# A change to a kernel

A Trainium2 kernel in raw Bass for eight cores. Each change is traced through the code before it is run; then its result is given, and at the end why.

## The inputs

From the reference program:

~~~python
D_MODEL = 1024
BATCH = 1
SEQ = 1024
DEPTH = 1
CHUNK = 64
PLE_DIM = 256
EPS = 1e-6
ATT_HEADS = 16
ATT_KV_HEADS = 4
ATT_HEAD_DIM = 64
WINDOW = 128
WINDOW_CHUNKS = WINDOW // CHUNK
REL_BUCKETS = 32
REL_MAX_DIST = 128
SSM_D_INNER = 2 * D_MODEL
SSM_HEAD_DIM = 64
SSM_HEADS = SSM_D_INNER // SSM_HEAD_DIM
SSM_GROUPS = 4
SSM_STATE = 128
SSM_CONV = 4
SSM_CONV_DIM = SSM_D_INNER + 2 * SSM_GROUPS * SSM_STATE
PEER_HEADS = 8
PEER_N_KEYS = 128
PEER_EXPERTS = PEER_N_KEYS * PEER_N_KEYS
PEER_TOPK = 16
PEER_QUERY_DIM = 256
PEER_HALF = PEER_QUERY_DIM // 2
PEER_TOKEN_BLOCK = 128
ATT_Q_W = ATT_HEADS * ATT_HEAD_DIM
ATT_KV_W = ATT_KV_HEADS * ATT_HEAD_DIM
IN_SPLITS = (ATT_Q_W, ATT_KV_W, ATT_KV_W, SSM_D_INNER, SSM_CONV_DIM, SSM_HEADS, D_MODEL, D_MODEL)
IN_WIDTH = sum(IN_SPLITS)
kernel_name = "hybrid_swa_ssd_peer_block"
~~~

The reference program's inputs, by name, type and shape, before any split over the cores:

~~~text
x: float32 [1, 1024, 1024]
p: float32 [1, 1, 1024, 256]
norm_mix_g: float32 [1, 1024]
w_in: float32 [1, 1024, 8736]
q_norm_g: float32 [1, 64]
k_norm_g: float32 [1, 64]
attn_sinks: float32 [1, 16]
rel_bias: float32 [32, 16]
conv_w: float32 [1, 4, 3072]
conv_b: float32 [1, 3072]
dt_bias: float32 [1, 32]
a_log: float32 [1, 32]
d_skip: float32 [1, 32]
ssm_norm_g: float32 [1, 2048]
w_o_attn: float32 [1, 1024, 1024]
w_o_ssm: float32 [1, 2048, 1024]
w_out: float32 [1, 1024, 1024]
norm_ffn_g: float32 [1, 1024]
w_peer_q: float32 [1, 1024, 2048]
peer_sub_keys: float32 [1, 8, 2, 128, 128]
peer_u: float32 [1, 16384, 1024]
peer_v: float32 [1, 16384, 1024]
norm_ple_g: float32 [1, 1024]
w_ple_gate: float32 [1, 1024, 1024]
w_ple: float32 [1, 256, 1024]
~~~

## The kernel

This version passes the check below. Parts that the changes do not touch are left out, as marked.

~~~python
import concourse.bass as bass
import concourse.mybir as mybir
from concourse.bass_utils import run_bass_kernel_spmd
from contextlib import ExitStack
import numpy as np
F32 = mybir.dt.float32
F32R = mybir.dt.float32r
U32 = mybir.dt.uint32
ACT = mybir.ActivationFunctionType
ALU = mybir.AluOpType
AX = mybir.AxisListType
CORES = 8
P = 128
T = 1024
HALF = 512
D = 1024
KD = D // P
BLOCKS = T // P
OWN = BLOCKS - 1
EPS = 1e-6
GROUPS = 4
SSM_HEADS = 32
# ... lines 23 to 41 left out
        self.engine, self.semaphore, self.count = engine, semaphore, 0
# ... lines 43 to 52 left out
def flat(ap):
    return ap.rearrange("p a b -> p (a b)")
class Constants:
    def __init__(self, nc, ctx):
        self.identity, self.later, self.upto, self.ones = (
            ctx.enter_context(nc.sbuf_tensor("const_" + what, [P, P], F32))[:] for what in ("identity", "later", "upto", "ones"))
class Stream:
    PLACES = 4
    def __init__(self, nc, ctx):
        with nc.sbuf_tensor("split_input", [P, 2, KD, T], F32R) as split_input:
# ... lines 63 to 70 left out
    def load(self, engine, weights, c):
        engine.dma_start(flat(self.place(c)), weights[c * P:(c + 1) * P, :]).then_inc(self.arrived[c % self.PLACES], 16)
# ... lines 73 to 76 left out
    def tile(self, c, t, k):
        at = t * D + k * P
        return self.place(c)[:, at // HALF, at % HALF:at % HALF + P]
Q_HEADS, KV_HEADS, HEAD_DIM = 16, 4, 64
HEADS_PER_KV = Q_HEADS // KV_HEADS
HEAD_ORDER = (0, 2, 1, 3)
HALO = 64
KEYS_SEEN = HALO + P
REL_COUNT = KEYS_SEEN + P - 1
REL_BUCKETS = 32
TILES = [("b", 0), ("b", 1), ("b", 2), ("c", 0), ("c", 1), ("b", 3), ("c", 2), ("c", 3)] + [("x", j) for j in range(X_TILES)]
X_AT = 2 * GROUPS
CONV_TILES = len(TILES)
SPLIT = [n for n, (kind, _) in enumerate(TILES) if kind != "c"]
# ... lines 91 to 94 left out
TURN_B = {2: (0, 1), 5: (2,), X_AT: (5,)}
SPLIT_BEHIND = {0: 2, 1: 5, 4: X_AT} | {n - 2: n for n in range(X_AT + 1, CONV_TILES)}
def prefix_phase(nc, a, const, stream, banks, halo_h, rstd_col, y_own, bias, rel_row_dram):
    name = "prefix"
    ctx = Phase(nc)
    with ctx:
        def sb(what, shape, dt=F32):
            return ctx.enter_context(nc.sbuf_tensor(f"{name}_{what}", shape, dt))
        def ps(what, shape):
            return ctx.enter_context(nc.psum_tensor(f"{name}_{what}", shape, F32))
        def sem(what):
            return ctx.semaphore(f"{name}_{what}")
        two = range(2)
        DEPTH = 4
        h_hi, h_lo = stream.split_input[:, 0, :, :], stream.split_input[:, 1, :, :]
        staging = sb("staging", [P, DEPTH, T])
        decay = staging[:, 0:2, :].rearrange("p b (h t) -> p b h t", h=HEADS_PER_GROUP)
# ... lines 112 to 123 stand in the diff
        rstd = sb("rstd", [P, T])
        padded = sb("padded", [P, T + TAPS - 1])
        square_sum = padded[:, 0:T]
# ... lines 127 to 134 stand in the diff
        onehot, rel_row = flat(causal_cb[0:REL_BUCKETS, :, :])[:, 0:REL_COUNT], flat(c_own[0:Q_HEADS, :, :])[:, 0:REL_COUNT]
        state = sb("state", [P, 2, HALF])
        from_state = sb("from_state", [P, HALF])
        skip = sb("skip", [P, 2, P])
        valid = sb("valid", [P, BLOCKS])
        dt_bias, rate, d_skip = (sb(what, [P, SSM_HEADS]) for what in ("dt_bias", "rate", "d_skip"))
        dt = sb("dt", [P, BLOCKS, SSM_HEADS])
        work = [sb(f"work{k}", [P, BLOCKS, SSM_HEADS]) for k in range(4)]
        step = sb("step", [P, BLOCKS, SSM_HEADS])
        after = sb("after", [P, OWN, SSM_HEADS])
        weight = sb("weight", [P, BLOCKS, SSM_HEADS])
        grown = sb("grown", [P, SSM_HEADS])
        odd_banks = ps("odd_banks", [P, 2, HALF])
        turn = ps("turn", [P, 2, HALF])
        small = ps("small", [P, HALF])
        sums = ps("sums", [P, 4, P])
        turn_blocks = turn[:, :, :].rearrange("p a (c k) -> p (a c) k", k=P)
        raw_in = [sem(f"raw_in{b}") for b in range(RAW)]
        a_in = [sem(f"a_in{b}") for b in range(DEPTH)]
        (gain_in, small_in, wdt_in, taps_in, high, low, product, evacuated, convolved, silued, turned, b_kept, skipped,
         a_high, a_low, squared, added, summed, inverted, rooted, root_made, root_spread, rstd_ready, chain,
# ... lines 156 to 162 stand in the diff
                "root_made", "root_spread", "rstd_ready", "chain", "wdt_high", "wdt_split", "dt_made", "dt_rows_ready",
# ... lines 164 to 178 stand in the diff
        @block.sync
        def _(sp):
            def load(n):
                sp.dma_start(w_raw[:, n % RAW, :], a["w_xbc"][n * P:(n + 1) * P, :]).then_inc(raw_in[n % RAW], 16)
            load(0)
            for k in range(KD):
                if k >= DEPTH:
                    sp.wait_ge(a_low, k - DEPTH + 1)
                    sp.wait_ge(squared, k - DEPTH + 1)
                    sp.wait_ge(halo_made, k - DEPTH + 1)
# ... lines 189 to 191 left out
                if k == 1:
                    sp.dma_start(flat(wdt_raw[:]), a["w_dt"]).then_inc(wdt_in, 16)
# ... lines 194 to 200 left out
            sp.wait_ge(rest_used, 1)
# ... lines 202 to 204 left out
                stream.load(sp, a["w_stream"], c)
        @block.gpsimd
        def _(pool):
# ... lines 208 to 215 stand in the diff
                pool.wait_ge(a_in[k % DEPTH], 16 * (k // DEPTH + 1))
                pool.tensor_scalar(halo_h[:, k, :], staging[:, k % DEPTH, T - HALO_COLS:], gain[:, k:k + 1], None,
                                   ALU.mult).then_inc(halo_made, 1)
                if k == 1:
                    pool.dma_start(taps[:], a["conv"]).then_inc(taps_in, 16)
                    for dst, what in ((dt_bias, "dt_bias"), (rate, "a_log"), (d_skip, "d_skip")):
                        pool.dma_start(dst[:], a[what].partition_broadcast(P)).then_inc(small_in, 16)
                    pool.dma_start(valid[:], a["valid"]).then_inc(small_in, 16)
            pool.wait_ge(row_ready, 1)
# ... lines 225 to 234 stand in the diff
            pool.wait_ge(small_in, 64)
            pool.wait_ge(dt_acted, 1)
            link(pool.tensor_scalar(one_more, small_exp, 1.0, None, ALU.add))
# ... lines 238 to 241 left out
            pool.sem_inc(rounded_ready, 1)
# ... lines 243 to 245 left out
            pool.wait_ge(rounded_inverted, 1)
# ... lines 247 to 250 left out
            link(pool.tensor_tensor(dt[:], dt[:], valid[:].unsqueeze(2).to_broadcast(STEPS), ALU.mult))
# ... lines 252 to 258 left out
        def _(pe):
# ... lines 260 to 270 left out
            def multiply_last():
# ... lines 272 to 276 left out
                mm.then_inc(rest_used, 1)
# ... lines 278 to 302 left out
            def sum_squares():
                pe.wait_ge(added, KD - 1)
                for c in range(BLOCKS):
                    mm = pe.matmul(turn[:, 0, c:c + 1], square_sum[:, c * P:(c + 1) * P], const.ones[:, 0:1],
                                   start=True, stop=True)
                mm.then_inc(summed, 1)
            def spread_root():
                pe.wait_ge(root_made, 1)
                for half in two:
                    mm = pe.matmul(turn[:, half, :], const.ones,
                                   diagonal[:, 4 * half:4 * half + 4, :].rearrange("p a b -> p (a b)"),
                                   start=True, stop=True)
                mm.then_inc(root_spread, 1)
            def multiply_dt():
                pe.wait_ge(wdt_split, 1)
# ... lines 318 to 327 stand in the diff
                if is_c(n):
                    pe.wait_ge(raw_in[n % RAW], 16 * (n // RAW + 1))
                    pe.wait_ge(halo_made, KD)
# ... lines 331 to 334 left out
                    return
                pe.wait_ge(low, order(n) + 1)
                for k in range(KD):
# ... lines 338 to 348 stand in the diff
                mm.then_inc(turned, 1)
# ... lines 350 to 357 stand in the diff
                earlier = OWN * SSM_HEADS
                pe.matmul(small[:, 0:earlier], const.later, flat(step[:, 0:OWN, :]), start=True, stop=False)
                pe.matmul(small[:, 0:earlier], const.ones, flat(after[:]), start=False, stop=True)
                pe.matmul(small[:, earlier:earlier + SSM_HEADS], const.upto, step[:, OWN, :],
                          start=True, stop=True).then_inc(steps_summed, 1)
            def multiply_cb():
                pe.wait_ge(silued, X_AT)
                for g in range(GROUPS):
                    mm = pe.matmul(sums[:, g, :], b_own[:, g, :], c_own[:, g, :], start=True, stop=True)
                mm.then_inc(cb_made, 1)
            def segments(g, r):
# ... lines 369 to 376 left out
                pe.matmul(small[:, :], const.later, steps_in[:, 4 * r:4 * r + 4, :].rearrange("p a b -> p (a b)"),
                          start=True, stop=True).then_inc(segments_made, 1)
            def sum_tile(j):
# ... lines 380 to 385 left out
                for c in range(OWN):
                    pe.matmul(sums[:, slot, :], b_nat[:, c, g, :], x_scaled[:, j % 2, c, :],
                                   start=(c == 0), stop=(c == OWN - 1))
                pe.wait_ge(decay_ready, 2 * g + 2)
                for h in two:
                    mm = pe.matmul(sums[:, 2 + slot, 64 * h:64 * h + 64],
# ... lines 392 to 394 left out
            def read_state(g):
                pe.wait_ge(state_kept, TILES_PER_GROUP * (g + 1))
                pe.wait_ge(segments_read, min(2 * g + 4, 2 * GROUPS))
                pe.matmul(small[:, :], c_own[:, g, :], state[:, g % 2, :], start=True, stop=True).then_inc(off_made, 1)
            def raise_clock():
                pe.wait_ge(ones_made, 1)
                for _ in range(WARM_UP):
                    pe.matmul(turn[:, 0, 0:P], const.ones, const.ones, start=True, stop=True)
# ... lines 403 to 421 stand in the diff
                elif n == CONV_TILES - 1:
                    multiply_last()
                elif n == CONV_TILES:
                    keys_and_values(0)
                elif n == CONV_TILES + 1:
# ... lines 427 to 431 left out
                if X_AT <= n - 1 < CONV_TILES:
                    turn_tile(n - 1)
                if n == X_AT:
                    sum_steps()
                    multiply_cb()
                if X_AT <= n - 2 < CONV_TILES:
                    sum_tile(n - 2 - X_AT)
                g, r = divmod(n - X_AT, TILES_PER_GROUP)
# ... lines 440 to 445 left out
        def _(act):
            def split(n):
# ... lines 448 to 450 left out
                act.activation(w_hi[:, order(n) % 2, :], w_raw[:, n % RAW, :], ACT.Copy).then_inc(high, 1)
            def start():
                split(0)
                act.wait_ge(gain_in, 16)
                for k in range(KD):
                    act.wait_ge(a_in[k % DEPTH], 16 * (k // DEPTH + 1))
                    part, g = staging[:, k % DEPTH, :], gain[:, k:k + 1]
                    act.activation(h_hi[:, k, :], part, ACT.Copy, scale=g).then_inc(a_high, 1)
                    if k >= 3:
                        act.wait_ge(added, k - 2)
                    act.activation(square_sum if k == 0 else square[:, k % 2, :], part, ACT.Square).then_inc(squared, 1)
# ... lines 462 to 478 stand in the diff
                    act.activation(c_own[:, TILES[n][1], :], conv[:, n % 3, 0:P], ACT.Silu).then_inc(silued, 1)
                    return
                tile = conv[:, n % 3, :]
                if n >= X_AT:
                    act.activation(tile, tile, ACT.Silu).then_inc(silued, 1)
                    return
                act.activation(tile, tile, ACT.Silu).then_inc(silued, 1)
                act.wait_ge(silued, n + 1)
                act.activation(b_own[:, TILES[n][1], :], tile[:, OWN * P:], ACT.Copy)
            def keep_b(n):
                act.wait_ge(turned, order(n) + 1)
                act.activation(b_nat[:, :, TILES[n][1], :], turn_blocks[:, 0:OWN, :], ACT.Copy).then_inc(b_kept, 1)
# ... lines 491 to 498 left out
            def decays():
                act.wait_ge(steps_summed, 1)
                act.activation(flat(weight[:, 0:OWN, :]), small[:, 0:OWN * SSM_HEADS], ACT.Exp)
                act.activation(grown[:], small[:, OWN * SSM_HEADS:BLOCKS * SSM_HEADS], ACT.Exp).then_inc(decays_out, 1)
            def segment_decays(g, r):
# ... lines 504 to 508 left out
                act.activation(decay[:, g % 2, 4 * r:4 * r + 4, :], small[:, :].rearrange("p (h t) -> p h t", h=4),
                               ACT.Exp).then_inc(segments_read, 1)
            def keep_state(j):
                g, k = divmod(j, TILES_PER_GROUP)
                act.wait_ge(within_made, j + 1)
                if k == 0 and g >= 2:
# ... lines 515 to 521 stand in the diff
                for b in TURN_B.get(n, ()):
                    keep_b(b)
                if n == X_AT:
                    decays()
# ... lines 526 to 531 left out
                g, r = divmod(n - X_AT, TILES_PER_GROUP)
                if 0 <= g < GROUPS and r < 2:
                    segment_decays(g, r)
                if X_AT <= n - 2 < CONV_TILES:
                    keep_state(n - 2 - X_AT)
        @block.vector
        def _(dve):
            link = Links(dve, chain)
            def split(n):
                dve.wait_ge(high, order(n) + 1)
                dve.tensor_tensor(w_lo[:, order(n) % 2, :], w_raw[:, n % RAW, :], w_hi[:, order(n) % 2, :].bitcast(F32),
                                  ALU.subtract).then_inc(low, 1)
            def split_input():
                dve.wait_ge(gain_in, 16)
                for k in range(KD):
                    dve.wait_ge(a_high, k + 1)
                    dve.scalar_tensor_tensor(out=h_lo[:, k, :], in0=staging[:, k % DEPTH, :], scalar=gain[:, k:k + 1],
                                             in1=h_hi[:, k, :].bitcast(F32), op0=ALU.mult, op1=ALU.subtract
                                             ).then_inc(a_low, 1)
                    if k >= 1:
# ... lines 552 to 554 left out
                        dve.tensor_tensor(square_sum, square_sum, square[:, k % 2, :], ALU.add).then_inc(added, 1)
# ... lines 556 to 559 left out
            def norm():
# ... lines 561 to 566 left out
                dve.wait_ge(const_in, 80)
                dve.tensor_tensor(diagonal, const.identity.unsqueeze(1).to_broadcast(shape),
                                  rstd_col[:].unsqueeze(2).to_broadcast(shape), ALU.mult).then_inc(root_made, 1)
            def evacuate(n):
# ... lines 571 to 573 left out
                link(dve.tensor_tensor(place, bank(n)[:, 0:cols], rstd[:, T - cols:], ALU.mult))
                dve.sem_inc(evacuated, 1)
            def convolve(n):
# ... lines 577 to 591 left out
                                                   op0=ALU.mult, op1=ALU.add)
                    if k < TAPS - 2:
                        link(ins)
                ins.then_inc(convolved, 1)
# ... lines 596 to 603 stand in the diff
                dve.wait_ge(dt_turned, 1)
                link(dve.tensor_tensor(raw_dt, small[:, 0:BLOCKS * SSM_HEADS].rearrange("p (c h) -> p c h", h=SSM_HEADS),
                                       dt_bias[:].unsqueeze(1).to_broadcast(STEPS), ALU.add))
                link(dve.scalar_tensor_tensor(out=small_exp, in0=raw_dt, scalar=-1.0, in1=raw_dt, op0=ALU.mult, op1=ALU.max))
                dve.sem_inc(dt_asked, 1)
            def invert_rounded():
                dve.wait_ge(rounded_ready, 1)
                dve.reciprocal(step[:], step[:]).then_inc(rounded_inverted, 1)
# ... lines 612 to 615 left out
            def mask_cb():
                dve.wait_ge(cb_made, 1)
                dve.tensor_tensor(causal_cb[:], sums[:, :, :], const.upto.unsqueeze(1).to_broadcast([P, GROUPS, P]),
                                  ALU.mult).then_inc(cb_ready, 1)
                dve.wait_ge(cb_ready, 1)
            def spread_steps(g):
# ... lines 622 to 625 left out
                dve.tensor_tensor(steps_in, const.upto.unsqueeze(1).to_broadcast(shape),
# ... lines 627 to 633 left out
            def scale_x(j):
                dve.wait_ge(turned, order(X_AT + j) + 1)
# ... lines 636 to 638 left out
                heads = slice(2 * j, 2 * j + 2)
# ... lines 640 to 645 left out
            def start_y(j):
                dve.wait_ge(state_kept, j + 1)
                dve.wait_ge(skipped, j + 1)
                dve.tensor_tensor(y_own[:, j * P:(j + 1) * P], sums[:, 2 + j % 2, :], skip[:, j % 2, :],
                                  ALU.add).then_inc(y_started, 1)
            def add_state(g):
                dve.wait_ge(off_made, g + 1)
                heads = slice(HEADS_PER_GROUP * g, HEADS_PER_GROUP * (g + 1))
                shape = [P, HEADS_PER_GROUP, 64]
                link(dve.tensor_tensor(from_state[:].rearrange("p (h d) -> p h d", d=64),
                                       small[:, :].rearrange("p (h d) -> p h d", d=64),
# ... lines 657 to 659 left out
                out = y_own[:, g * HALF:(g + 1) * HALF]
                dve.tensor_tensor(out, out, from_state[:], ALU.add)
            def make_rel_row():
                dve.wait_ge(row_made, 1)
                dve.tensor_copy(rel_row, small[0:Q_HEADS, 0:REL_COUNT]).then_inc(row_ready, 1)
            dve.memset(const.ones, 1.0).then_inc(ones_made, 1)
# ... lines 666 to 672 stand in the diff
            dve.wait_ge(rstd_ready, 1)
            for n in range(CONV_TILES + 3):
                if n < CONV_TILES:
# ... lines 676 to 684 left out
                if n == X_AT - 1:
                    dve.wait_ge(steps_ready, 1)
                    spread_steps(0)
                if n == X_AT:
                    weigh_tokens()
                if n == X_AT:
                    mask_cb()
                if X_AT <= n - 1 < CONV_TILES:
                    scale_x(n - 1 - X_AT)
                if X_AT <= n - 2 < CONV_TILES:
                    start_y(n - 2 - X_AT)
                g, r = divmod(n - X_AT, TILES_PER_GROUP)
# ... lines 697 to 702 left out
NORMED = Q_HEADS + 2 * KV_HEADS
Q_TILES = Q_HEADS * HEAD_DIM // P
# ... lines 705 to 719 left out
class ExpertInputs:
    def __init__(self, nc, ctx, halo_h):
        def sb(what, shape):
            return ctx.enter_context(nc.sbuf_tensor("experts_" + what, shape, F32))
# ... lines 724 to 728 left out
    def load(self, engine, a):
# ... lines 730 to 732 left out
        for dst, source in loads:
            engine.dma_start(dst[:], source).then_inc(self.arrived, 16)
        self.all = 16 * (len(loads) + 1)
    def load_embedding(self, engine, a):
        engine.dma_start(flat(self.w_ple), a["w_ple"]).then_inc(self.arrived, 16)
def mix_phase(nc, a, const, stream, banks, experts, halo_h, rstd_col, y, bias, x1, mixed, x_t):
    name = "mix"
    ctx = Phase(nc)
    with ctx:
        def sb(what, shape, dt=F32):
            return ctx.enter_context(nc.sbuf_tensor(f"{name}_{what}", shape, dt))
        def ps(what, shape):
            return ctx.enter_context(nc.psum_tensor(f"{name}_{what}", shape, F32))
        def sem(what):
            return ctx.semaphore(f"{name}_{what}")
# ... lines 748 to 750 left out
        q_t, k_t = sb("q_t", [P, Q_TILES, P]), sb("k_t", [P, 4, 2 * P])
        qk, square = sb("qk", [P, NORMED, HEAD_DIM]), sb("square", [P, NORMED * HEAD_DIM])
# ... lines 753 to 761 left out
        attended_hi, attended_lo = (sb(what, [P, Q_TILES, P], F32R) for what in ("attended_hi", "attended_lo"))
# ... lines 763 to 776 left out
        o_acc = ps("o_acc", [P, 2, 2, P])
        turn = ps("turn", [P, 4, P])
# ... lines 779 to 802 left out
        def turn_bank(r):
            b = TURN_BANK[r]
            if b == 0:
                return turn[:, :, :]
            if b <= 2:
                return t_acc[:, b - 1, :, :]
            if b == 3:
                return o_acc[:, :, :, :].rearrange("p a b c -> p (a b) c")
            return s_acc[:, 2 * (b - 4):2 * (b - 3), :].rearrange("p a (b c) -> p (a b) c", c=P)
# ... lines 812 to 815 left out
        def _(sp):
            sp.dma_start(sink[:], a["attn_sinks"].partition_broadcast(P)).then_inc(small_in, 16)
            for dst, what in ((qk_gain, "qk_norm_g"), (y_gain, "ssm_norm_g")):
                sp.dma_start(dst[:], a[what]).then_inc(small_in, 16)
# ... lines 820 to 830 left out
        def _(pe):
# ... lines 832 to 845 left out
            def output_split(o, blocks):
# ... lines 847 to 849 left out
                hi, lo = {"q": (own_hi, own_lo), "z": (own_hi, own_lo), "gs": (own_hi, own_lo), "ga": (own_hi, own_lo), "os": (y_hi, y_lo), "oa": (attended_hi, attended_lo), "out": (mixed_hi, mixed_lo)}[kind]
# ... lines 851 to 966 left out
        def _(act):
            own = rstd_col[:, OWN:OWN + 1]
            def take(o):
# ... lines 970 to 973 left out
                if kind == "kv":
                    root = rstd_col[:, OWN - 1 + o:OWN + o]
                    at = Q_HEADS + KV_HEADS * o
                    act.activation(flat(qk[:, at:at + KV_HEADS, :]), source[:, 0:HALF // 2], ACT.Copy, scale=root)
                    act.activation(v[:, o, :], source[:, HALF // 2:], ACT.Copy, scale=root).then_inc(act_taken, 1)
                elif kind == "q":
                    heads = flat(qk[:, 8 * (o - 2):8 * (o - 1), :])
                    act.activation(heads, source, ACT.Copy, scale=own).then_inc(act_taken, 1)
                elif kind == "z":
                    act.activation(z[:, (o - 4) * HALF:(o - 3) * HALF], source, ACT.Silu, scale=own).then_inc(act_taken, 1)
                else:
                    branch_of, half = divmod(o - 8, 2)
                    act.activation(gates[:, branch_of, half * HALF:(half + 1) * HALF], source, ACT.Sigmoid,
                                   scale=own).then_inc(act_taken, 1)
            def norm_qk():
                act.wait_ge(act_taken, 4)
                act.activation(square[:], flat(qk[:]), ACT.Square).then_inc(qk_squared, 1)
                act.wait_ge(qk_inverted, 1)
                act.activation(head_root[:], head_aux[:], ACT.Sqrt).then_inc(qk_rooted, 1)
# ... lines 993 to 999 stand in the diff
                    act.activation(k_t[:, :, at:at + P], turn_bank(r), ACT.Copy,
                                   scale=qk_gain[:, 1:2]).then_inc(turn_kept, 1)
                elif r < QK_ROUNDS + Y_ROUNDS:
                    for n in range(4):
                        j = 4 * (r - QK_ROUNDS) + n
                        ins = act.activation(y_hi[:, j, :], turn_bank(r)[:, n, :], ACT.Copy, scale=y_gain[:, j:j + 1])
                    ins.then_inc(high_kept, 1)
                else:
                    at = 4 * (r - QK_ROUNDS - Y_ROUNDS)
                    act.activation(mixed_hi[:, at:at + 4, :], turn_bank(r), ACT.Copy).then_inc(high_kept, 1)
            def split(c):
# ... lines 1011 to 1014 left out
                elif c == 12:
# ... lines 1016 to 1021 left out
                for half in range(2):
                    act.activation(high_part(c, half), stream.place(c)[:, HALVES[half], :], ACT.Copy).then_inc(high_made, 1)
            def split_own():
                act.activation(own_hi, halo_h[:, :, P:], ACT.Copy).then_inc(own_high, 1)
# ... lines 1026 to 1036 left out
            def keep_probs(s):
# ... lines 1038 to 1040 left out
                act.activation(prob_t[:, :, :, :], t_acc[:, :, :, :], ACT.Copy).then_inc(probs_kept, 1)
# ... lines 1042 to 1092 left out
        def _(dve):
            link = Links(dve, chain)
            def norm_qk():
# ... lines 1096 to 1104 left out
                for b in range(2):
                    keys = qk[:, Q_HEADS + KV_HEADS * b:Q_HEADS + KV_HEADS * (b + 1), :]
                    roots = head_root[:, Q_HEADS + KV_HEADS * b:Q_HEADS + KV_HEADS * (b + 1)]
# ... lines 1108 to 1113 left out
            def tops(s):
                b, heads = s % 2, slice(HEADS_PER_KV * s, HEADS_PER_KV * (s + 1))
# ... lines 1116 to 1118 left out
                dve.scalar_tensor_tensor(out=score[:, b, :, :], in0=s_acc[:, :, 0:KEYS_SEEN], scalar=HEAD_DIM ** -0.5,
                                         in1=bias[:, heads, :], op0=ALU.mult, op1=ALU.add).then_inc(scaled, 1)
# ... lines 1121 to 1124 left out
                dve.tensor_tensor(sink_gap[:, b, :], sink[:, heads], top[:, b, :], ALU.subtract).then_inc(topped, 1)
            def normalise(s):
# ... lines 1127 to 1129 left out
                link(dve.reciprocal(inverse[:, b, :], denom[:, b, :]))
                dve.tensor_tensor(prob[:, b, :, HALO:], prob[:, b, :, HALO:],
                                  inverse[:, b, :].unsqueeze(2).to_broadcast([P, 4, KEYS_SEEN]),
                                  ALU.mult).then_inc(probs_ready, 1)
# ... lines 1134 to 1141 stand in the diff
                if r < QK_ROUNDS + Y_ROUNDS:
                    for n in range(4):
                        j = 4 * (r - QK_ROUNDS) + n
                        ins = dve.scalar_tensor_tensor(out=y_lo[:, j, :], in0=turn_bank(r)[:, n, :], scalar=y_gain[:, j:j + 1],
                                                       in1=y_hi[:, j, :].bitcast(F32), op0=ALU.mult, op1=ALU.subtract)
                else:
                    at = 4 * (r - QK_ROUNDS - Y_ROUNDS)
                    ins = dve.tensor_tensor(mixed_lo[:, at:at + 4, :], turn_bank(r), mixed_hi[:, at:at + 4, :].bitcast(F32),
                                            ALU.subtract)
                ins.then_inc(turn_kept, 1)
            def split(c, halves=(0, 1)):
                for i in halves:
                    half = HALVES[i]
                    dve.wait_ge(high_made, 2 * SPLITS.index(c) + i + 1)
                    dve.tensor_tensor(stream.rest(c)[:, half, :], stream.place(c)[:, half, :],
                                      high_part(c, i).bitcast(F32), ALU.subtract).then_inc(rest_made, 1)
            def split_own():
                dve.wait_ge(own_high, 1)
                dve.tensor_tensor(own_lo, halo_h[:, :, P:], own_hi.bitcast(F32), ALU.subtract).then_inc(own_split, 1)
            def gate_y(g):
                dve.wait_ge(act_taken, 5 + g)
                part = slice(g * HALF, (g + 1) * HALF)
                dve.tensor_tensor(y[:, part], y[:, part], z[:, part], ALU.mult).then_inc(gated, 1)
            def norm_y():
                dve.wait_ge(y_squared, 1)
                link(dve.tensor_scalar(y_mean[:], y_mean[:], 1.0 / HALF, EPS, ALU.mult, ALU.add))
# ... lines 1168 to 1246 left out
def peer_phase(nc, a, const, stream, gate_acc, experts, x1, x_t, x_parts, x2, out_dram, stored):
    name = "peer"
    ctx = Phase(nc)
    with ctx:
        def sb(what, shape, dt=F32):
            return ctx.enter_context(nc.sbuf_tensor(f"{name}_{what}", shape, dt))
        def ps(what, shape):
            return ctx.enter_context(nc.psum_tensor(f"{name}_{what}", shape, F32))
        def sem(what):
            return ctx.semaphore(f"{name}_{what}")
        two = range(2)
        RING, QUAD, DIAGONALS = 8, 4, 4
# ... lines 1259 to 1261 left out
        rows = sb("rows", [P, RING, 2 * D])
# ... lines 1263 to 1283 left out
        turn = ps("turn", [P, KD, P])
# ... lines 1285 to 1395 left out
        def _(act):
# ... lines 1397 to 1403 left out
            for head in range(PEER_HEADS):
# ... lines 1405 to 1407 left out
                act.activation(query[:, head % 2, :, :], query_acc[:, head % 2, :, :], ACT.Copy).then_inc(query_kept, 1)
# ... lines 1409 to 1413 left out
            for n, slots in enumerate(ROUNDS):
                first, end = slots[0], slots[-1] + 1
                if first == 2 * TOP:
                    act.wait_ge(ple_made, 1)
                    act.activation(ple[:], flat(gate_acc[:, :, :]), ACT.Copy).then_inc(ple_kept, 1)
# ... lines 1419 to 1431 left out
                if n in PIECES:
# ... lines 1433 to 1436 left out
                    act.activation(gate_high[half][:, blocks, :], stream.place(GATE_CHUNK + half)[:, blocks, :],
                                   ACT.Copy).then_inc(gate_split, 1)
            for part in two:
                blocks = slice(part * KD // 2, (part + 1) * KD // 2)
                act.wait_ge(turn_kept, part + 1)
                act.activation(x_hi[:, blocks, :], x_t[:, blocks, :], ACT.Copy).then_inc(x_high, 1)
# ... lines 1443 to 1454 left out
        def _(dve):
# ... lines 1456 to 1526 left out
            for n, slots in enumerate(ROUNDS):
# ... lines 1528 to 1533 left out
                if n in PIECES:
# ... lines 1535 to 1537 left out
                    dve.tensor_tensor(stream.rest(GATE_CHUNK + half)[:, blocks, :], stream.place(GATE_CHUNK + half)[:, blocks, :],
                                      gate_high[half][:, blocks, :].bitcast(F32), ALU.subtract).then_inc(gate_rest, 1)
                if head + 2 < PEER_HEADS and at // QUAD < len(ROUTE):
                    ROUTE[at // QUAD](head + 2)
            for half in two:
                dve.wait_ge(summed, half + 1)
                part_cols = slice(half * HALF, (half + 1) * HALF)
                dve.tensor_tensor(x2[:, part_cols], x1[:, part_cols], expert_acc[:, half, :], ALU.add).then_inc(x2_made, 1)
            for half in two:
                dve.wait_ge(turned, half + 1)
                blocks = slice(half * KD // 2, (half + 1) * KD // 2)
                gains = experts.ple_gain[:, blocks].unsqueeze(2).to_broadcast([P, KD // 2, P])
                dve.tensor_tensor(x_t[:, blocks, :], turn[:, blocks, :], gains, ALU.mult).then_inc(turn_kept, 1)
            for half in two:
                blocks = slice(half * KD // 2, (half + 1) * KD // 2)
                dve.wait_ge(x_high, half + 1)
                dve.tensor_tensor(x_lo[:, blocks, :], x_t[:, blocks, :], x_hi[:, blocks, :].bitcast(F32), ALU.subtract
# ... lines 1555 to 1561 left out
            for half in two:
                part_cols = slice(half * HALF, (half + 1) * HALF)
                dve.wait_ge(opened, half + 1)
                dve.wait_ge(ple_kept, 1)
                link(dve.tensor_tensor(gated[:, part_cols], gated[:, part_cols], ple[:, part_cols], ALU.mult))
                dve.tensor_tensor(gated[:, part_cols], gated[:, part_cols], x2[:, part_cols], ALU.add).then_inc(finished, 1)
NEGATIVE = -1e30
# ... lines 1569 to 1575 stand in the diff
    rel = np.arange(REL_COUNT) - (REL_COUNT - P)
    near = np.abs(rel)
    far = 8 + sum((rel * rel >= 64 * 2 ** q).astype(np.int64) for q in range(1, 8))
    bucket = np.where(rel > 0, 16, 0) + np.where(near < 8, near, far)
    c["bucket_onehot"] = (np.arange(REL_BUCKETS)[:, None] == bucket[None, :]).astype(np.float32)
    c["count"] = np.broadcast_to(np.arange(TOP, dtype=np.float32), (P, TOP)).copy()
    return c
def core_constants(core):
    at = np.arange(P)
# ... lines 1585 to 1591 stand in the diff
        def sb(what, shape):
            return ctx.enter_context(nc.sbuf_tensor(what, shape, F32))
        const = Constants(nc, ctx)
        stored = ctx.enter_context(nc.semaphore("stored"))
# ... lines 1596 to 1601 left out
        bias = sb("bias", [P, Q_HEADS, KEYS_SEEN])
        banks = ctx.enter_context(nc.psum_tensor("banks", [P, 2, HALF], F32))
        prefix_phase(nc, a, const, stream, banks, halo_h, rstd_col, y, bias, rel_row)
        experts, x_t = ExpertInputs(nc, ctx, halo_h), sb("x_t", [P, KD, P])
        mix_phase(nc, a, const, stream, banks, experts, halo_h, rstd_col, y, bias, x1, x2, x_t)
        peer_phase(nc, a, const, stream, banks, experts, x1, x_t, x_parts, x2, out, stored)
# ... lines 1608 to 1610 left out
def moving_chunks(w):
    k, n = w.shape[0] // D, w.shape[1] // HALF
    return w.reshape(k, KD, P, n, HALF).transpose(3, 0, 2, 1, 4).reshape(n * k * P, KD * HALF)
# ... lines 1614 to 1620 left out
def shared_arrays(i):
# ... lines 1622 to 1630 left out
    return {
# ... lines 1632 to 1643 left out
        "qk_norm_g": np.stack([np.tile(one["q_norm_g"], 2), np.tile(one["k_norm_g"], 2)], axis=1),
# ... lines 1645 to 1672 left out
~~~

## The check

Each version is built for the chip and then run in the instruction-level simulator with its race detector on. The run must end, and the outputs must be finite and agree with the reference within bounds. A version can fail by a data race, a semaphore race, a deadlock, NaN or inf, wrong values, a read of memory that it has not written, or a refusal by the build. The simulator fills memory that was never written with NaN and refuses most reads of bytes that still belong to an earlier tile.

## Change 1, to the kernel above

~~~diff
--- before.py
+++ after.py
@@ -112,12 +112,12 @@
         x_scaled = staging[:, 2:4, :].rearrange("p b (c k) -> p b c k", c=BLOCKS)
         RAW = 3
         w_raw, w_hi, w_lo = sb("w_raw", [P, RAW, D]), sb("w_hi", [P, 2, D], F32R), sb("w_lo", [P, 2, D], F32R)
-        wdt_raw, wdt_hi, wdt_lo = (sb("wdt_" + what, [P, KD, SSM_HEADS], dt)
-                                   for what, dt in (("raw", F32), ("hi", F32R), ("lo", F32R)))
+        wdt_raw, wdt_parts = sb("wdt_raw", [P, KD, SSM_HEADS]), sb("wdt_parts", [P, KD, 2 * SSM_HEADS], F32R)
+        wdt_hi, wdt_lo = wdt_parts[:, :, 0:SSM_HEADS], wdt_parts[:, :, SSM_HEADS:]
         square = sb("square", [P, 2, T])
         steps_in = square[:, 0, :].rearrange("p (h t) -> p h t", h=HEADS_PER_GROUP)
         diagonal = square[:, 0, :].rearrange("p (c t) -> p c t", t=P)
-        dt_rows = square[0:SSM_HEADS, 1, :]
+        dt_rows = square[0:2 * SSM_HEADS, 1, :]
         gain = sb("gain", [P, KD])
         taps = sb("taps", [P, CONV_TILES, TAPS + 1])
         mean, aux = sb("mean", [P, BLOCKS]), sb("aux", [P, BLOCKS])
@@ -127,8 +127,7 @@
         padded_c = sb("padded_c", [P, C_COLS])
         conv = sb("conv", [P, 3, T])
         b_nat = sb("b_nat", [P, OWN, GROUPS, P])
-        bias_rev = b_nat[:].rearrange("p c g n -> p (c g n)")[:, 0:Q_HEADS * KEYS_SEEN].rearrange("p (h k) -> p h k", h=Q_HEADS)
-        mask, flip = sb("mask", [P, KEYS_SEEN]), sb("flip", [P, P])
+        mask, fold = sb("mask", [P, KEYS_SEEN]), sb("fold", [2 * SSM_HEADS, SSM_HEADS])
         rel_bias = sb("rel_bias", [REL_BUCKETS, Q_HEADS])
         b_own, c_own = sb("b_own", [P, GROUPS, P]), sb("c_own", [P, GROUPS, P])
         causal_cb = sb("causal_cb", [P, GROUPS, P])
@@ -156,7 +155,7 @@
          wdt_high, wdt_split, dt_made, dt_rows_ready, dt_turned, dt_asked, dt_acted, steps_ready, steps_summed, decays_out,
          weight_ready, cb_made, cb_ready, steps_spread, segments_made, segments_read, decay_ready, x_ready,
          state_kept, within_made, y_started, off_made, off_added, rel_small_in, const_in, row_made, row_ready, row_stored, rel_in,
-         flipped, bias_out, halo_made, rest_used, ones_made, pool_chain, rounded_ready, rounded_inverted) = (
+         halo_made, rest_used, ones_made, pool_chain, rounded_ready, rounded_inverted) = (
             sem(s) for s in (
                 "gain_in", "small_in", "wdt_in", "taps_in", "high", "low", "product", "evacuated", "convolved", "silued",
                 "turned", "b_kept", "skipped", "a_high", "a_low", "squared", "added", "summed", "inverted", "rooted",
@@ -164,15 +163,13 @@
                 "dt_turned", "dt_asked", "dt_acted", "steps_ready", "steps_summed", "decays_out", "weight_ready", "cb_made",
                 "cb_ready", "steps_spread", "segments_made", "segments_read", "decay_ready", "x_ready",
                 "state_kept", "within_made", "y_started", "off_made", "off_added", "rel_small_in", "const_in", "row_made", "row_ready",
-                "row_stored", "rel_in", "flipped", "bias_out", "halo_made", "rest_used", "ones_made", "pool_chain", "rounded_ready", "rounded_inverted"))
+                "row_stored", "rel_in", "halo_made", "rest_used", "ones_made", "pool_chain", "rounded_ready", "rounded_inverted"))
         STEPS = [P, BLOCKS, SSM_HEADS]
         raw_dt, small_exp, one_more, log = (w[:] for w in work)
         def is_c(n):
             return TILES[n][0] == "c"
         def order(n):
             return SPLIT.index(n)
-        def flipped_pair(n):
-            return turn[:, n % 2, 0:2 * KEYS_SEEN]
         def bank(n):
             return flat((odd_banks if n % 2 else banks)[:, :, :])
         block = ctx.enter_context(nc.Block())
@@ -208,8 +205,8 @@
             pool.dma_start(gain[:], a["norm_mix_g"]).then_inc(gain_in, 16)
             for dst, what in ((rel_bias[:], "rel_bias"), (onehot, "bucket_onehot")):
                 pool.dma_start(dst, a[what]).then_inc(rel_small_in, 16)
-            for dst, what in ((const.identity, "identity"), (const.later, "later"), (const.upto, "upto"), (flip[:], "flip"),
-                              (mask[:], "band_mask")):
+            for dst, what in ((const.identity, "identity"), (const.later, "later"), (const.upto, "upto"),
+                              (fold[:], "fold"), (mask[:], "band_mask")):
                 pool.dma_start(dst, a[what]).then_inc(const_in, 16)
             pool.wait_ge(gain_in, 16)
             for k in range(KD):
@@ -225,10 +222,9 @@
             pool.dma_start(rel_row_dram, rel_row).then_inc(row_stored, 16)
             pool.wait_ge(row_stored, 16)
             toeplitz = bass.AP(rel_row_dram.tensor, 0, [[1, P], [REL_COUNT, Q_HEADS], [1, KEYS_SEEN]])
-            pool.dma_start(bias_rev, toeplitz).then_inc(rel_in, 16)
+            pool.dma_start(bias[:], toeplitz).then_inc(rel_in, 16)
             pool.wait_ge(rel_in, 16)
             pool.wait_ge(const_in, 80)
-            pool.wait_ge(bias_out, Q_HEADS // 2)
             pool.tensor_tensor(bias[:], bias[:], mask[:].unsqueeze(1).to_broadcast([P, Q_HEADS, KEYS_SEEN]), ALU.add)
             link = Links(pool, pool_chain)
             rounded, lost = step[:], dt[:]
@@ -318,10 +314,11 @@
                 for k in range(KD):
                     if k == KD // 4:
                         spread_root()
-                    for n_pass, (w, h) in enumerate(((wdt_hi, h_hi), (wdt_hi, h_lo), (wdt_lo, h_hi))):
-                        for half, out in enumerate((small[0:SSM_HEADS, :], flat(sums[0:SSM_HEADS, :, :]))):
-                            mm = pe.matmul(out, w[:, k, :], h[:, k, half * HALF:(half + 1) * HALF],
-                                           start=(k == 0 and n_pass == 0), stop=(k == KD - 1 and n_pass == 2))
+                    parts = ((2 * SSM_HEADS, h_hi), (SSM_HEADS, h_lo))
+                    for n_pass, (rows, h) in enumerate(parts if k < KD - 1 else parts[::-1]):
+                        for half, out in enumerate((small[0:rows, :], flat(sums[0:rows, :, :]))):
+                            mm = pe.matmul(out, wdt_parts[:, k, 0:rows], h[:, k, half * HALF:(half + 1) * HALF],
+                                           start=(k == 0 and n_pass == 0), stop=(k == KD - 1 and n_pass == 1))
                 mm.then_inc(dt_made, 1)
             def multiply(n):
                 pe.wait_ge(evacuated, n - 1)
@@ -338,11 +335,9 @@
                     multiply_input(n, k)
             def turn_tile(n):
                 pe.wait_ge(silued, n + 1)
-                if n == 0:
-                    pe.wait_ge(bias_out, Q_HEADS // 2)
-                elif n <= X_AT:
+                if 0 < n <= X_AT:
                     pe.wait_ge(b_kept, order(n))
-                else:
+                elif n > X_AT:
                     pe.wait_ge(skipped, n - X_AT)
                 for c in range(BLOCKS):
                     mm = pe.transpose(turn_blocks[:, c, :], conv[:, n % 3, c * P:(c + 1) * P], const.identity)
@@ -350,8 +345,8 @@
             def turn_dt():
                 pe.wait_ge(dt_rows_ready, 1)
                 for c in range(BLOCKS):
-                    mm = pe.transpose(small[:, c * SSM_HEADS:(c + 1) * SSM_HEADS], dt_rows[:, c * P:(c + 1) * P],
-                                      const.identity[0:SSM_HEADS, 0:SSM_HEADS])
+                    mm = pe.matmul(small[:, c * SSM_HEADS:(c + 1) * SSM_HEADS], dt_rows[:, c * P:(c + 1) * P], fold[:],
+                                   start=True, stop=True)
                 mm.then_inc(dt_turned, 1)
             def sum_steps():
                 pe.wait_ge(steps_ready, 1)
@@ -403,19 +398,9 @@
             def rel_rows():
                 pe.wait_ge(rel_small_in, 32)
                 pe.matmul(small[0:Q_HEADS, 0:REL_COUNT], rel_bias[:], onehot, start=True, stop=True).then_inc(row_made, 1)
-            def flip_bias():
-                pe.wait_ge(rel_in, 16)
-                pe.wait_ge(const_in, 80)
-                pe.wait_ge(rstd_ready, 1)
-                for n in range(Q_HEADS // 2):
-                    if n >= 2:
-                        pe.wait_ge(bias_out, n - 1)
-                    pe.matmul(flipped_pair(n), flip[:], flat(bias_rev[:, 2 * n:2 * n + 2, :]),
-                              start=True, stop=True).then_inc(flipped, 1)
             raise_clock()
             multiply_as_it_comes()
             multiply_dt()
-            flip_bias()
             for n in range(2, CONV_TILES + 3):
                 if n < CONV_TILES - 1:
                     multiply(n)
@@ -462,17 +447,12 @@
                     if k == 1:
                         split(1)
                 act.wait_ge(wdt_in, 16)
-                act.activation(wdt_hi[:], wdt_raw[:], ACT.Copy).then_inc(wdt_high, 1)
+                act.activation(wdt_hi, wdt_raw[:], ACT.Copy).then_inc(wdt_high, 1)
                 act.wait_ge(inverted, 1)
                 act.activation(rstd_col[:], aux[:], ACT.Sqrt).then_inc(rooted, 1)
                 act.wait_ge(root_spread, 1)
                 act.activation(rstd[:], flat(turn[:, :, :]), ACT.Copy).then_inc(rstd_ready, 1)
                 split(2)
-            def keep_bias():
-                for n in range(Q_HEADS // 2):
-                    act.wait_ge(flipped, n + 1)
-                    act.activation(bias[:, 2 * n:2 * n + 2, :], flipped_pair(n).rearrange("p (a b) -> p a b", a=2),
-                                   ACT.Copy).then_inc(bias_out, 1)
             def silu(n):
                 act.wait_ge(convolved, n + 1)
                 if is_c(n):
@@ -515,7 +495,6 @@
                     act.wait_ge(off_made, g - 1)
                 act.activation(state[:, g % 2, k * P:(k + 1) * P], sums[:, j % 2, :], ACT.Copy).then_inc(state_kept, 1)
             start()
-            keep_bias()
             for n in range(CONV_TILES + 2):
                 if n > 0 and n in SPLIT_BEHIND:
                     split(SPLIT_BEHIND[n])
@@ -596,8 +575,9 @@
                 dve.wait_ge(convolved, n + 1)
             def keep_dt_rows():
                 dve.wait_ge(dt_made, 1)
-                dve.tensor_tensor(dt_rows[:, 0:HALF], small[0:SSM_HEADS, :], rstd[0:SSM_HEADS, 0:HALF], ALU.mult)
-                dve.tensor_tensor(dt_rows[:, HALF:], flat(sums[0:SSM_HEADS, :, :]), rstd[0:SSM_HEADS, HALF:],
+                rows = slice(0, 2 * SSM_HEADS)
+                dve.tensor_tensor(dt_rows[:, 0:HALF], small[rows, :], rstd[rows, 0:HALF], ALU.mult)
+                dve.tensor_tensor(dt_rows[:, HALF:], flat(sums[rows, :, :]), rstd[rows, HALF:],
                                   ALU.mult).then_inc(dt_rows_ready, 1)
             def ask_exps():
                 dve.wait_ge(small_in, 64)
@@ -666,7 +646,7 @@
             split(0)
             split_input()
             dve.wait_ge(wdt_high, 1)
-            dve.tensor_tensor(wdt_lo[:], wdt_raw[:], wdt_hi[:].bitcast(F32), ALU.subtract).then_inc(wdt_split, 1)
+            dve.tensor_tensor(wdt_lo, wdt_raw[:], wdt_hi.bitcast(F32), ALU.subtract).then_inc(wdt_split, 1)
             norm()
             dve.memset(padded[:, 0:TAPS - 1], 0.0)
             dve.wait_ge(taps_in, 16)
@@ -993,7 +973,7 @@
             def keep_round(r):
                 act.wait_ge(turned, r + 1)
                 if r < 2:
-                    act.activation(q_t[:, 4 * r:4 * r + 4, :], turn_bank(r), ACT.Copy,
+                    act.activation(q_t[:, 4 * r:4 * r + 4, ::-1], turn_bank(r), ACT.Copy,
                                    scale=qk_gain[:, 0:1]).then_inc(turn_kept, 1)
                 elif r < QK_ROUNDS:
                     at = (r - 2) * P
@@ -1134,8 +1114,9 @@
             def drain(s):
                 dve.wait_ge(summed_up, s + 1)
                 tiles = slice(2 * s, 2 * s + 2)
-                link(dve.tensor_copy(attended_hi[:, tiles, :], o_acc[:, s % 2, :, :]))
-                dve.tensor_tensor(attended_lo[:, tiles, :], o_acc[:, s % 2, :, :], attended_hi[:, tiles, :].bitcast(F32),
+                forward = o_acc[:, s % 2, :, ::-1]
+                link(dve.tensor_copy(attended_hi[:, tiles, :], forward))
+                dve.tensor_tensor(attended_lo[:, tiles, :], forward, attended_hi[:, tiles, :].bitcast(F32),
                                   ALU.subtract).then_inc(drained, 1)
             def keep_rest(r):
                 dve.wait_ge(high_kept, r - QK_ROUNDS + 1)
@@ -1569,7 +1550,7 @@
 def shape_constants():
     c = {}
     c["identity"] = np.eye(P, dtype=np.float32)
-    c["flip"] = np.ascontiguousarray(c["identity"][::-1])
+    c["fold"] = np.tile(np.eye(SSM_HEADS, dtype=np.float32), (2, 1))
     at = np.arange(P)
     c["later"] = (at[:, None] > at[None, :]).astype(np.float32)
     c["upto"] = (at[:, None] <= at[None, :]).astype(np.float32)
@@ -1585,7 +1566,7 @@
     age = np.arange(KEYS_SEEN)[None, :] // HALO - (at // HALO)[:, None]
     seen = ((age == 0) | (age == 1)) & ((core > 0) | (np.arange(KEYS_SEEN)[None, :] >= HALO))
     valid = np.broadcast_to(np.arange(BLOCKS)[None, :] >= OWN - core, (P, BLOCKS))
-    return {"band_mask": np.where(seen, 0.0, NEGATIVE).astype(np.float32), "valid": valid.astype(np.float32)}
+    return {"band_mask": np.where(seen, 0.0, NEGATIVE).astype(np.float32)[::-1], "valid": valid.astype(np.float32)}
 def build_layer(nc, a, out):
     rel_row = nc.dram_tensor("scratch_rel_row", (Q_HEADS, REL_COUNT), F32, kind="Internal").ap()
     with ExitStack() as ctx:
~~~

### Trace

1. The hunks in order.
- `wdt_hi`/`wdt_lo` become column halves of one `wdt_parts` [P, 8, 64] F32R. `dt_rows` grows from 32 to 64 partitions of `square[:, 1, :]`.
- `bias_rev` (over `b_nat`) and `flip` go; `fold` [64, 32] comes.
- Semaphores `flipped` and `bias_out` go, with `flipped_pair` (banks of `turn`).
- Pool's constant loads swap `flip` for `fold`, still five DMAs. The Toeplitz DMA now writes `bias` directly, and Pool's `bias_out` wait goes.
- `multiply_dt` issues a 64-row and a 32-row product per k. `turn_tile(0)` loses its `bias_out` wait.
- `turn_dt` uses matmuls against `fold`. PE's `flip_bias` goes, with waits on `rel_in`, `const_in`, `rstd_ready` and `bias_out`.
- ACT's `keep_bias` goes, with its `flipped` waits. DVE's `keep_dt_rows` handles 64 rows, and the `wdt_lo` subtraction takes views.
- In the mix phase, `q_t` is written with `::-1` and `o_acc` is read with `::-1`. The host constants gain `fold`, and `band_mask` is row-reversed.

2. `multiply_dt` flags. At k=0 pass 0 is (64, `h_hi`) with start=True, once in `small` and once in `sums`, which are different banks. This clears quadrants 0 and 1 of each and sets their bits. Pass 1 is (32, `h_lo`), start=False, and adds in quadrant 0. A middle trip, k=3, adds both. At k=7 the order reverses, so the 64-row product is last and carries stop. Rows 0..31 get hi·hi + hi·lo, and rows 32..63 get lo·hi: the old three products. The start covers every partition that is later added to.

3. `fold`. `np.tile(eye(32), (2, 1))` is [64, 32]. Each `turn_dt` matmul has K=64, M=128, N=32, so out[t, h] = dt_rows[h, t] + dt_rows[32+h, t]. Eight starts in one bank on disjoint columns clear only bits, and nothing accumulates across them. Multiplying both halves by `rstd[rows, ...]` is linear. `rstd` is written on all 128 partitions from `turn`, and DVE waits `rstd_ready` before its loop.

4. Does PE read `fold` before it lands, now that its own `const_in` wait is gone? Five DMAs give 80. DVE `norm` does `dve.wait_ge(const_in, 80)` before `root_made`, and `spread_root` does `pe.wait_ge(root_made, 1)` before `turn_dt`. That chain closes it, and covers `const.identity` too.

5. Does `turn_tile(0)` overwrite `turn` while ACT copies it to `rstd`? It waits `silued` 1. That needs `convolved` 1, which DVE reaches only after `dve.wait_ge(rstd_ready, 1)`; `rstd_ready` is that copy's own increment. Closed. Tiles 1, 2, 5 and 8 keep `b_kept`, and later ones keep `skipped`.

6. `wdt_parts` order. ACT writes columns 0..31 of each k and increments `wdt_high`. DVE waits for it, writes columns 32..63 and increments `wdt_split`, for which PE waits. `dt_rows` on 64 partitions reuses `square` slot 1. DVE read the k=7 square there for `added`, and the write follows `dt_made` and the norm chain. No new hazard there.

7. Query reversal. The Toeplitz AP gives bias[p, h, k] = row[h, p + k]; the old flip turned row p into 127 − p. Now row p stands for query 127 − p. The mask is reversed likewise, and `q_t` column p holds query 127 − p. Sinks are the same on every partition. Softmax is per row, so `o_acc` columns are reversed, and `forward` undoes that. `turn_bank(3)` reads `o_acc` unreversed, but for other data. The reversed reads and writes are 4-byte with inner step −1, starting at an element boundary; the Trainium skill names step ±1 as an ordinary VectorE pattern. The values agree. The numpy view `[::-1]` has a negative stride, and its handling is in left-out host code.

8. `bias` ownership. Pool's DMA writes it, `pool.wait_ge(rel_in, 16)` follows, then Pool adds the mask. Nothing else in the prefix phase touches it, and `b_nat` is no longer shared.

9. What else did the removed chain order? `rel_row` is `flat(c_own[0:Q_HEADS, :, :])[:, 0:REL_COUNT]`, with REL_COUNT = 192 + 128 − 1 = 319. It covers partitions 0..15 of `c_own` tiles 0, 1 and columns 0..62 of tile 2. Pool reads it by `pool.dma_start(rel_row_dram, rel_row)`, whose completion is `row_stored` 16. ACT overwrites it in `silu(3)`, the first "c" tile: after `act.wait_ge(convolved, 4)` comes directly `act.activation(c_own[:, 0, :], ...)`.

10. Before the change, `keep_bias` waited `flipped`, PE's flip waited `rel_in` 16, and that DMA was issued only after `row_stored` 16. ACT's loop therefore began after the read had ended. Both links are removed, and no added wait names `row_stored` or `rel_in` outside Pool.

11. Does another path close it? `convolved` 4 depends on products, `rstd`, the taps and, for c tiles, `halo_made` 8. Pool posts all of its halo increments before the row store. `row_ready` is DVE's signal to Pool, in the wrong direction. The first Pool signal after the store for which DVE waits is `rounded_ready`, in `invert_rounded`; next is `steps_ready`, which DVE awaits at n = 7, well past tile 3. Where `invert_rounded` is called lies in a left-out part of DVE's loop. It protects tile 3 only if it precedes `convolve(3)`. Before it must come `dt_turned`, `dt_asked`, ACT's `dt_acted` and Pool's logarithm work, so a later place fits the pipeline better, though this is not shown.

12. Elapsed time would likely let the small DMA finish first, but that is not an order. The Trainium skill gives the completion semaphore as the only sign that a DMA has finished. A race detector would report the DMA read of `c_own` against ACT's write even if the values came out right.

13. Weighing. The arithmetic, reversal, PSUM flags and constant waits close. The open place is the write of `c_own[:, 0, :]` in `silu(3)` against the DMA that reads `rel_row`. The printed lines lose the only shown order, and a hidden call could restore it. The forecast is a data race there, with moderate confidence.

Verdict before the run: it fails with a data race (chance of passing: 42 in 100).

### Result

The version failed with a data race.

~~~text
RaceCondition: Single-core race (core 0)
WRITE(prefix_c_own) without proper synchronization with prior op READ(prefix_c_own) that updates prefix_row_stored to 16, but this WRITE only waited on prefix_row_stored >= 0. The prior op is SDMA packets on SWDGE queue 0 (qPoolDynamic) engines 0,1,2,3,4,5,6,7,8,9,10,11,12,13,14,15 (#13 on engine 0).
Prior Instruction I-151 :  PL DMACopy out=[dt.float32@scratch_rel_row_set:[[319, 16], [1, 319]]] in=[dt.float32@prefix_c_own_set:[[512, 16], [1, 319]]] queue=qPoolDynamic mode=Copy oob_is_err=True cce_op=AluOpType.bypass single_packet=False ant_dge_precooked=False  update:S[prefix_row_stored]+=16
Current Instruction I-1866 : ACT Activation out=[dt.float32@prefix_c_own_set:[[512, 128], [1, 128]]] in=[dt.float32@prefix_conv_set:[[3072, 128], [1, 128]], 0, 1, 0] func=ActivationFunctionType.Silu  update:S[prefix_silued]++1
~~~

## Why change 1 failed

Another version passed the same check. Against the failing version:

~~~diff
--- before.py
+++ after.py
@@ -456,6 +456,7 @@
             def silu(n):
                 act.wait_ge(convolved, n + 1)
                 if is_c(n):
+                    act.wait_ge(row_stored, 16)
                     act.activation(c_own[:, TILES[n][1], :], conv[:, n % 3, 0:P], ACT.Silu).then_inc(silued, 1)
                     return
                 tile = conv[:, n % 3, :]
~~~

The relative-position row is staged inside `c_own`: `rel_row` is `flat(c_own[0:Q_HEADS, :, :])[:, 0:REL_COUNT]`, 16 partitions by 319 words, as the blamed DMA I-151 shows. Pool reads it with `pool.dma_start(rel_row_dram, rel_row).then_inc(row_stored, 16)`, and only Pool waits for `row_stored`. ACT's `silu` later writes `act.activation(c_own[:, TILES[n][1], :], ...)` after nothing but `act.wait_ge(convolved, n + 1)`. The message finds that this write had only `prefix_row_stored >= 0` behind it.

Before the change, `keep_bias` stood ahead of ACT's silu loop and waited for `flipped`. PE raised `flipped` after `pe.wait_ge(rel_in, 16)`, and Pool issued the `rel_in` DMA after `pool.wait_ge(row_stored, 16)`. Removing `flip_bias` and `keep_bias` cut that chain. The write blamed is likely tile 3, the first "c" tile.

The repair adds `act.wait_ge(row_stored, 16)` directly before the write. This is a real cure: the DMA skill page says the full semaphore count is the ordering an author has. On a chip nothing in the printed code orders the two either, so a late DMA could store Silu output as bias rows. The store is issued far earlier, so the timing would probably hide it; not run.

The trace in hindsight. The forecast was right, and by the true cause. Steps 9 and 10 decided it: the alias of `rel_row` on `c_own`, then the removed chain from `row_stored` through `rel_in` and `flipped` to ACT. Recounted: REL_COUNT is 192 + 128 − 1 = 319, which covers tiles 0 and 1 and 63 columns of tile 2; the first "c" tile is n = 3. Step 11 left a doubt about where `invert_rounded` is called, in left-out lines; the message settles that no such path ordered the write. Step 7 left the handling of the reversed mask array to left-out host code; the repaired version, which keeps it, passes.

To carry over. When a change removes a stage between engines, list the waits that stage held, and check each buffer aliased under another name whose DMA read was ordered before a later write only through those waits.
